# A change to a kernel

A Trainium2 kernel in raw Bass. Each change is traced through the code before it is run; then its result is given, and at the end why.

## The inputs

From the reference program:

~~~python
D_MODEL = 2048
BATCH = 1
SEQ = 256
DEPTH = 2
MEM_LEN = 256
HEAD_DIM = 128
MIX_W = D_MODEL
MEM_HEADS = 4
MEM_W = MEM_HEADS * HEAD_DIM
POOL_W = MIX_W - MEM_W
POOL_WINDOWS = (2, 4, 8, 16)
POOL_GROUPS = len(POOL_WINDOWS)
POOL_GC = POOL_W // POOL_GROUPS
NSA_W = MIX_W - MEM_W
NSA_HEADS = NSA_W // HEAD_DIM
NSA_KV_HEADS = 4
NSA_GROUP = NSA_HEADS // NSA_KV_HEADS
NSA_KV_W = NSA_KV_HEADS * HEAD_DIM
CMP_LEN = 32
CMP_STRIDE = 16
CMP_HID = 256
SEL_LEN = 64
SEL_TOPK = 16
WINDOW = 512
Q_CHUNK = 32
ROT_DIM = HEAD_DIM // 4
ROPE_THETA = 500000.0
NORM_EPS = 1e-6
FORCE_SCORE = 1e4
NEG_INF = -1e30
DEPTH_2 = 1
CHUNK = 64
Q_BLOCK = 128
HEAD_DIM_2 = 64
N_HEADS_DIFF = D_MODEL // (4 * HEAD_DIM_2)
N_HEADS_SB = D_MODEL // (4 * HEAD_DIM_2)
N_HEADS_CH = D_MODEL // (4 * HEAD_DIM_2)
DIFF_WIDTH = N_HEADS_DIFF * 2 * HEAD_DIM_2
SB_WIDTH = N_HEADS_SB * HEAD_DIM_2
CH_WIDTH = N_HEADS_CH * HEAD_DIM_2
MIX_WIDTH = DIFF_WIDTH + SB_WIDTH + CH_WIDTH
LEFT_CHUNKS = 8
def setup_inputs(seed=0):
    out = dict(first_inputs(seed))
    for name, value in second_inputs(seed + 1).items():
        if name != "x":
            out[name + "_2"] = value
    return out
def setup_inputs(seed=0):
    import zlib
    import numpy as np
    out = dict(_drawn_inputs(seed))
    spreads = {}
    factors = {'mem_norm_g': 8.0,
     'kv_norm_g': 5.76,
     'lambda_q2_2': 8.0,
     'lambda_k2_2': 7.136,
     'diff_subln_2': 2.77,
     'sb_norm_2': 2.828,
     'ch_norm_2': 2.772,
     'conv_b_2': 7.008,
     'cmp_pe': 5.885,
     'lambda_q1_2': 64.0,
     'lambda_k1_2': 8.0,
     'ffn_norm_2': 3.381}
    for name, (base, spread) in spreads.items():
        noise = np.random.default_rng([zlib.crc32(name.encode()), seed]).standard_normal(out[name].shape)
        drawn = base * np.exp(spread * noise) if base else spread * noise
        out[name] = jnp.asarray(drawn.astype(out[name].dtype))
    for name, factor in factors.items():
        out[name] = (out[name] * factor).astype(out[name].dtype)
    return out
~~~

## The kernel

This version passes the check below. Parts that the changes do not touch are left out, as marked.

~~~python
from contextlib import ExitStack
import math
import numpy as np
import concourse.bass as bass
from concourse import mybir
F32 = mybir.dt.float32
F32R = mybir.dt.float32r
I32 = mybir.dt.int32
BF16 = mybir.dt.bfloat16
ALU = mybir.AluOpType
ACT = mybir.ActivationFunctionType
AX = mybir.AxisListType
D = 2048
T = 256
# ... lines 15 to 19 left out
SHIFT = 8
# ... lines 21 to 48 left out
def constants():
    c = [np.zeros((128, w), np.float32) for w in (NCON, NCON2, NCON3)]
    def put(n, a):
        which = 1 if n in ("blk", "tri", "sbn", "sbm") else 2 if n in ("dd", "chm") else 0
# ... lines 53 to 76 left out
    half = 16
# ... lines 78 to 96 left out
def mem_piece(j):
    return [f"l_mem{n}" for n, (a, b) in enumerate(MEMP) if a <= j < b][0]
# ... lines 99 to 101 left out
    for _ in range(2):
# ... lines 103 to 113 left out
class Waits:
    def __init__(self, e, sems):
        self.e, self.sems, self.met = e, sems, {}
    def wait_ge(self, name, value):
        if self.met.get(name, 0) < value:
            self.e.wait_ge(self.sems[name], value)
            self.met[name] = value
class Side:
    def __init__(self):
        self.on = []
# ... lines 124 to 135 left out
    for _ in range(n):
        yield
    yield from steps
class Plan:
    def __init__(self, A):
        self.A = A
        self.units, self.end, self.bank, self.out, self.half, self.zb = [], {}, {}, {}, {}, []
# ... lines 143 to 145 left out
    def unit(self, ap, n, shift=0):
        self.units.append((ap, n, shift))
    def take(self, tile):
        self.bank[tile] = ("g", self.takes % 2)
        self.takes += 1
    def close(self, tile, by="out"):
# ... lines 152 to 166 left out
    def pair(self, tile, name, u0=0):
# ... lines 168 to 176 left out
    def group(self, tiles, name):
        for i, tile in enumerate(tiles):
            if i < 2:
                self.take(tile)
            else:
                self.bank[tile] = ("t", i - 2)
        for u in range(8):
            self.unit(self.A[name][u], 1024)
            if u >= 6:
                self.close(tiles[2 * u - 12])
                self.close(tiles[2 * u - 11])
            self.step()
# ... lines 189 to 211 left out
def plan(A):
    P = Plan(A)
# ... lines 214 to 238 left out
    P.between = P.compress()
# ... lines 240 to 247 left out
    for _ in P.between:
# ... lines 249 to 273 left out
    for hv in range(2):
        first = 22 * hv
        if hv == 0:
            P.group([(n, j) for j in range(2) for n in ("wg", "wu")], "gu")
            first = 2
# ... lines 279 to 286 left out
class Memory:
    def __init__(self, nc, ctx):
        def alloc(stack, name, shape, dt=F32):
            return stack.enter_context(nc.sbuf_tensor("s_" + name, shape, dt))
        def fix(name, shape, dt=F32):
            return alloc(ctx, name, shape, dt)
        self.ST = fix("stage", [128, NS, UW])
# ... lines 294 to 296 left out
        self.WH, self.WL = self.W[:, :, 0, :], self.W[:, :, 1, :]
        self.X = fix("x", [128, KT, T])
        self.C = fix("cons", [128, NCON])
        self.V = fix("vec", [128, NVEC])
# ... lines 301 to 310 left out
        self.EPS = fix("eps", [128, 4])
# ... lines 312 to 320 left out
        self.PSG = [ctx.enter_context(nc.psum_tensor(f"psg{i}", [128, 512], F32)) for i in range(2)]
# ... lines 322 to 326 left out
        self.RH = alloc(to2, "rh", [128, 2, KT, T], F32R)
# ... lines 328 to 337 left out
        self.MEM = alloc(l00, "mem", [128, KT, T])
# ... lines 339 to 404 left out
    def vec(self, n, j):
        return self.V[:, VEC[n] + j:VEC[n] + j + 1]
# ... lines 407 to 414 left out
    def staged(self, c, n):
        s = self.ST[:, c % NS, 0:n]
        return s.rearrange("p (k c) -> p k c", k=KT) if n == KT * 36 else s
    def hid(self, part):
        return self.HT[:, part, :, :].rearrange("p a (h n) -> p a h n", h=4)[:, :, :, 0:16]
    def product(self, bank):
        return self.PSG[bank[1]] if bank[0] == "g" else self.PST[:, bank[1], :]
def result(P, M, t, q):
    i, last = NORM["fin"] % 2, P.bank[("wd", 1), KT - 1][1]
# ... lines 424 to 429 stand in the diff
    w, side, done = Waits(e, S), Side(), [0]
    held = {}
    ident, ones = M.con("ident", 128), M.ONE[:, :]
    def vacant(*banks):
        for b in banks:
            if b in held:
                w.wait_ge(*held[b])
    def unit():
        done[0] += 1
        side.tick()
    def three(o, wh, wl, x, first, last):
        xh, xl = x
        e.matmul(o, wh, xh, start=first, stop=False)
        e.matmul(o, wh, xl, start=False, stop=False)
        return e.matmul(o, wl, xh, start=False, stop=last)
    def ready(name, base=0):
        return lambda k: w.wait_ge(name + "l", base + k + 1)
# ... lines 447 to 454 stand in the diff
            xh, xx, _ = x(k0 + kk)
            begin, end = first and kk == 0, last and kk == nk - 1
            e.matmul(o, M.WH[:, r, ws], xx, start=begin, stop=False)
            m = e.matmul(o[:, T:2 * T], M.WL[:, r, ws], xh, start=False, stop=end)
        m.then_inc(S["units"], 1)
    def tile(t, x, ready, sizes=(8, 8), k0=0, mw=128):
        bank = P.bank[t]
        vacant(bank)
        held[bank] = P.out[t]
        k = k0
        for n, nk in enumerate(sizes):
            b_unit(M.product(bank)[0:mw, :], nk, k, n == 0, n == len(sizes) - 1, x, ready, mw)
            k += nk
# ... lines 468 to 482 stand in the diff
            for k, p, n in steps:
                ws = slice(128 * n, 128 * n + 128)
                if k == 0:
                    vacant(P.bank[tiles[p]])
                    held[P.bank[tiles[p]]] = P.out[tiles[p]]
                if u in (0, 6, 7) or p == 0:
# ... lines 489 to 499 stand in the diff
                hook()
            unit()
    def pair(t, x, ready):
        banks = [P.bank[t, i] for i in range(2)]
        vacant(banks[0])
        for u in range(8):
            c = done[0]
            r = c % NR
            w.wait_ge("wl", c + 1)
            steps = [(kk, i) for i in range(2) for kk in range(2)] if u in (0, 7) else [(kk, i) for kk in range(2) for i in range(2)]
            for n, (kk, i) in enumerate(steps):
# ... lines 511 to 514 left out
                xh, _, xl = x(k)
                ts, ws = slice(128 * i, 128 * i + 128), slice(SHIFT + 512 * kk, SHIFT + 512 * kk + 512)
                o = M.product(banks[i])
                e.matmul(o[:, :], xh[:, ts], M.WH[:, r, ws], start=(k == 0), stop=False)
                e.matmul(o[:, :], xh[:, ts], M.WL[:, r, ws], start=False, stop=False)
                m = e.matmul(o[:, :], xl[:, ts], M.WH[:, r, ws], start=False, stop=(k == 15))
                if u == 7 and n == 1:
                    m.then_inc(S["half"], 1)
            m.then_inc(S["units"], 1)
            unit()
        for i in range(2):
            held[banks[i]] = P.out[t, i]
    def residual(name, x, ready, order=(0, 1), early=4, sizes=(8, 8)):
        at = [sum(sizes[:m]) for m in range(len(sizes))]
        for n, m in enumerate(order):
# ... lines 530 to 533 left out
    def norm_rows(n, parts):
        i = NORM[n]
        vacant(("o", i % 2))
        for p, (mat, acc) in enumerate(parts):
            m = e.matmul(M.PSO[i % 2][:, 0:T], mat, acc, start=(p == 0), stop=(p == len(parts) - 1))
        m.then_inc(S["nr_mm"], 1)
        held["o", i % 2] = ("nr_dve", 3 * i + 1)
    def norm_cols(n, parts):
        i = NORM[n]
        vacant(("o", i % 2))
        for t in range(2):
            for p, (mat, acc) in enumerate(parts):
                m = e.matmul(M.PSO[i % 2][:, t:t + 1], acc[:, t * 128:t * 128 + 128], mat[:, 0:1], start=(p == 0), stop=(p == len(parts) - 1))
        m.then_inc(S["nr_mm"], 1)
        held["o", i % 2] = ("nr_dve", 3 * i + 1)
    def transposes(n, srcs, pieces):
        vacant(("t", 0), ("t", 1))
        for h, src in enumerate(srcs):
# ... lines 552 to 554 left out
        held["t", 0] = held["t", 1] = ("at_pt", n + 1)
    def token_rows(n, ticks):
        for _ in range(ticks):
# ... lines 558 to 560 left out
        w.wait_ge("eps", 5)
        w.wait_ge("nr_dg", i + 1)
        for t in range(2):
            m = e.matmul(M.PSO[i % 2][:, t * 128:t * 128 + 128], ones, M.NW[:, t * 128:t * 128 + 128], start=True, stop=True)
        m.then_inc(S["nr_mm"], 1)
        held["o", i % 2] = ("nr_rb", i + 1)
    def lam():
        for _ in range(14):
# ... lines 569 to 571 left out
        e.matmul(M.PSO[0][:, 0:2], ones[0:64, :], M.LAM[:, 4:6], start=True, stop=True).then_inc(S["lam_mm"], 1)
        held["o", 0] = ("lam_act", 1)
    def mem_head(l, j):
        n = HEAD[f"mem{l}"] + j
        q, mk, mv = ((M.QM0, M.MK0, M.MV0), (M.QM1, M.MK1, M.MV1))[l]
# ... lines 577 to 582 left out
        for t in range(2):
            m = e.matmul(M.PSS[:, j % 2, t * T:t * T + T], q[:, j, t * 128:t * 128 + 128], mk[:, j, :], start=True, stop=True)
        m.then_inc(S["at_s"], 1)
        held["s", j % 2] = ("at_ex", n + 1)
        for _ in range(4):
# ... lines 588 to 598 left out
        held["o", j % 2] = ("y_w", YAT[f"mem{l}"] + j + 1)
    def pool_group(g):
        for i in range(3):
            tile(("z", 3 * g + i), H0, ready("h0"))
        for a, nt in ((0, 2), (2, 1)):
            c = done[0]
            r = c % NR
            w.wait_ge("wl", c + 1)
            w.wait_ge("rpl", g + 1)
            for i in range(a, a + nt):
                bank = ("t", 0) if i == 2 else ("o", i)
                o = M.PST[:, 0, 0:T] if i == 2 else M.PSO[i][:, 0:T]
                vacant(bank)
                for k in range(3):
                    ws = slice(((i - a) * 3 + k) * 128, ((i - a) * 3 + k + 1) * 128)
                    m = three(o, M.WH[:, r, ws], M.WL[:, r, ws], (M.RP[g % 2][:, 0, k, :], M.RP[g % 2][:, 1, k, :]), k == 0, k == 2)
                if i == 0:
                    m.then_inc(S["wp0"], 1)
                held[bank] = ("y_w", YAT["pool"] + 3 * g + i + 1)
# ... lines 618 to 620 left out
            unit()
    def kv_cols():
        yield
        norm_cols("kv_c", [(ones, M.ACC[0][:, :])])
    def compress():
        for v in range(2):
# ... lines 627 to 629 left out
            for m in range(8):
                c = done[0]
                r = c % NR
                w.wait_ge("wl", c + 1)
                w.wait_ge("zbl", 8 * v + m + 1)
                zb = M.ZB[m % 3]
                for i in range(4):
                    ws = slice(i * 256, i * 256 + 256)
# ... lines 638 to 655 left out
            w.wait_ge("wl", c + 1)
            w.wait_ge("htl", v + 1)
            vacant(("o", 0))
            for k in range(2):
                ws = slice(k * 128, k * 128 + 128)
# ... lines 661 to 672 left out
    def gate_tile():
        bank = P.bank["gate"]
        vacant(bank)
        held[bank] = P.out["gate"]
        c = done[0]
        r = c % NR
        w.wait_ge("wl", c + 1)
# ... lines 680 to 712 left out
    def nsa_head(h):
# ... lines 714 to 724 left out
        for _ in range(4):
# ... lines 726 to 738 left out
        for i, vv in enumerate((M.VS, M.VW)):
            vs = slice(g * 128, g * 128 + 128)
# ... lines 741 to 743 left out
        held["o", h % 2] = ("y_w", YAT["nsa"] + h + 1)
    def eff_norms():
        yield
        parts = [(ones, M.ACC[1][:, :]), (M.OEPS[:, :], M.ACC[0][:, :])]
        norm_cols("eff_c", parts)
        yield
        norm_rows("eff_a", [(ones, M.ACC[0][:, :])])
# ... lines 751 to 754 left out
    def ch_pair(p):
# ... lines 756 to 758 left out
        for hh in range(2):
            rows = slice(64 * hh, 64 * hh + 64)
# ... lines 761 to 764 left out
        held["s", 0] = held["s", 1] = ("ch_bias", p + 1)
        for _ in range(4):
# ... lines 767 to 774 left out
        held["t", 0] = held["t", 1] = ("l2_pt", p + 1)
# ... lines 776 to 782 left out
        for hh in range(2):
            rows, vs = slice(64 * hh, 64 * hh + 64), slice((2 * p + hh) * 64, (2 * p + hh) * 64 + 64)
# ... lines 785 to 787 left out
        held["o", p % 2] = ("y_w", YAT["ch"] + p + 1)
# ... lines 789 to 791 left out
    def sb_pair(p):
# ... lines 793 to 796 left out
        for hh in range(2):
            rows = slice(64 * hh, 64 * hh + 64)
# ... lines 799 to 802 left out
        held["s", 0] = held["s", 1] = ("sb_max", p + 1)
        for _ in range(6):
# ... lines 805 to 809 left out
        for hh in range(2):
            t = M.PST[:, hh, :]
            e.matmul(t[:, 0:256], tri, sc[:, hh, 0:256], start=True, stop=False)
            e.matmul(t[:, 128:256], ones, sc[:, hh, 256:384], start=False, stop=True)
            m = e.matmul(t[:, 256:384], tri, sc[:, hh, 256:384], start=True, stop=True)
        m.then_inc(S["sb_cum"], 1)
        held["t", 0] = held["t", 1] = ("sb_log", p + 1)
# ... lines 817 to 823 left out
        for hh in range(2):
            rows, vs = slice(64 * hh, 64 * hh + 64), slice((2 * p + hh) * 64, (2 * p + hh) * 64 + 64)
# ... lines 826 to 828 left out
        held["o", n % 2] = ("y_w", YAT["sb"] + p + 1)
        yield
        head_norm(n, M.con2("blk", 128), 64)
    def diff_head(h):
# ... lines 833 to 839 left out
        for q, (a, b) in enumerate(CSEG):
            for c in range(2):
                rows = slice(64 * c, 64 * c + 64)
                m = e.matmul(M.PSS[:, c, a:b], qa[rows, 0, 128 * q:128 * q + 128], qa[rows, 1, 0:b - a], start=False, stop=q == 1)
        m.then_inc(S["l2_s"], 1)
        held["s", 0] = held["s", 1] = ("l2_ex", 5 + h)
        for _ in range(5):
# ... lines 847 to 853 left out
        held["t", 0] = held["t", 1] = ("l2_pt", 5 + h)
# ... lines 855 to 858 left out
        vacant(("o", n % 2))
        ob, vs = M.PSO[n % 2], slice(h * 128, h * 128 + 128)
        e.matmul(ob[:, 0:T], M.VA[:, 0, vs], M.PT2[:, 0:256], start=True, stop=False)
        e.matmul(ob[:, 128:T], M.VA[:, 1, vs], M.PT2[:, 256:384], start=False, stop=True).then_inc(S["l2_o"], 1)
        held["o", n % 2] = ("y_w", YAT["diff"] + h + 1)
        yield
        head_norm(n, ones, 128)
# ... lines 866 to 872 stand in the diff
    group([("mk", 1, j) for j in range(4)], Y, ready("m1"))
    pair(("mv", 1), Y, ready("m1"))
    for j in range(4):
        tile(("qm", 0, j), H, ready("h0"))
    def u_group(g):
        for i in range(3):
            tile(("u", 3 * g + i), H, ready("h0"))
    u_group(0)
    for j in range(4):
        tile(("zm", 0, j), H, ready("h0"))
# ... lines 883 to 887 left out
    def y0(k):
        w.wait_ge("y_lo", YAT["pool"] + k + 1 if k < 12 else YAT["mem0"] + k - 11)
# ... lines 890 to 894 left out
    def kv_hook():
        w.wait_ge("sqk", KT)
        norm_rows("kv", [(ones, M.ACC[0][:, :])])
        side.start(kv_cols())
    group([("kc", j) for j in range(4)], H, ready("kv"), kv_hook)
    side.start(compress())
    for j in range(4):
        tile(("vc", j), H, ready("kv"))
    for n in ("ks", "kw"):
        for j in range(4):
            tile((n, j), H, ready("kv"))
    pair("vs", H, ready("kv"))
    pair("vw", H, ready("kv"))
# ... lines 908 to 924 left out
    residual("wo1", H, y1, early=8)
    def eff_hook():
        w.wait_ge("sqc1", KT)
        w.wait_ge("sqc2", KT)
        norm_rows("eff", [(ones, M.ACC[1][:, :]), (M.OEPS[:, :], M.ACC[0][:, :])])
        side.start(eff_norms())
    group([("qc", j) for j in range(4)], Y, ready("hc"), eff_hook)
# ... lines 932 to 948 left out
    residual("wo2", H, y2, (1, 0), 12)
    def ffn_hook():
        w.wait_ge("sqf", KT)
        norm_rows("ffn", [(ones, M.ACC[0][:, :])])
    for hv in range(2):
        first = 22 * hv
        if hv == 0:
            group([(n, j) for j in range(2) for n in ("wg", "wu")], Y, ready("hf"), ffn_hook)
            first = 2
        for j in range(first, 22 * hv + 22):
# ... lines 959 to 967 left out
    def sums(acc, begin):
        for t in range(2):
            m = e.matmul(M.PSO[NORM["fin"] % 2][:, t:t + 1], acc[:, 128 * t:128 * t + 128], ones[:, 0:1], start=begin and t == 0, stop=not begin and t == 1)
        return m
    last = P.bank[("wd", 1), KT - 1]
# ... lines 973 to 986 left out
def scalar_program(e, S, P, M):
    w, side, done = Waits(e, S), Side(), [0]
    def split():
        c = done[0]
        if c >= NTOT:
            return
        done[0] += 1
        _, n, shift = P.units[c]
        w.wait_ge(f"st{c % NS}", 16 * (c // NS + 1))
        if c >= NR:
            w.wait_ge("units", c - NR + 1)
        e.activation(M.weights(c, 0, n, shift), M.staged(c, n), ACT.Copy).then_inc(S["wh"], 1)
    def nxt(n=1):
        for _ in range(n):
            side.tick()
            split()
    def tables():
        e.preload_act_table_set("natural_log_exp_and_others")
    def high(R, j, src, gain, name):
        e.activation(R[:, 0, j, :], src, ACT.Copy, scale=gain).then_inc(S[name + "h"], 1)
    def rsqrt(n, dst, src, eps):
        i = NORM[n]
        w.wait_ge("nr_mm", i + 1)
        e.activation(dst, src, ACT.Ln, scale=1.0 / D, bias=M.EPS[:, eps:eps + 1]).then_inc(S["nr_act"], 1)
        w.wait_ge("nr_act", 2 * i + 1)
        e.activation(dst, dst, ACT.Exp, scale=-0.5).then_inc(S["nr_act"], 1)
    def norm_rows(n, rb, eps):
        rsqrt(n, M.RB[rb][:, :], M.PSO[NORM[n] % 2][:, 0:T], eps)
    def norm_cols(n, rc, eps):
        rsqrt(n, M.RC[rc][:, :], M.PSO[NORM[n] % 2][:, 0:2], eps)
    def v_tile(t, dst, rc):
        w.wait_ge("units", P.end[t, 1])
        e.activation(dst, M.product(P.bank[t, 1])[:, :], ACT.Copy, scale=M.RC[rc][:, 1:2]).then_inc(S["out_act"], 1)
# ... lines 1020 to 1024 left out
    def put_y(y, R, j):
        w.wait_ge("y_w", y + 1)
        e.activation(R[:, 0, j, :], M.YT[y % 2][:, :], ACT.Copy).then_inc(S["y_hi"], 1)
    def silu(*t):
        i = ZAT[t]
        yield
        w.wait_ge(*P.out[t])
        if i >= 2:
            w.wait_ge("z_d", i - 1)
# ... lines 1034 to 1043 stand in the diff
    def mem1():
        for j in range(KT):
            high(M.RY, j, M.MEM[:, j, :], M.vec("mg1", j), "m1")
            yield
    def token_norm(n, rc, ticks):
        i = NORM[n]
        for _ in range(ticks):
            yield
# ... lines 1052 to 1059 left out
        w.wait_ge("eps", 5)
# ... lines 1061 to 1064 left out
        for _ in range(4):
            yield
        w.wait_ge("nr_mm", i + 1)
        e.activation(M.RB[i][:, :], M.PSO[i % 2][:, 0:T], ACT.Copy).then_inc(S["nr_rb"], 1)
    def x_high():
        w.wait_ge("units", P.end[("mv", 0), 1])
        for j in range(KT):
            w.wait_ge(f"l_x{j // 4}", 16)
            high(M.RH, j, M.X[:, j, :], M.vec("ng0", j), "h0")
            yield
    def setup():
        for _ in range(6):
# ... lines 1077 to 1079 left out
        for _ in range(6):
# ... lines 1081 to 1088 left out
    def mem_head(l, j):
# ... lines 1090 to 1101 left out
        for _ in range(3):
# ... lines 1103 to 1106 left out
        e.activation(pt[j % 2][:, 0:512], M.PST[:, 0, :], ACT.Copy).then_inc(S["at_pt"], 1)
        yield
        yield
        put_y(YAT[f"mem{l}"] + j, (M.RY, M.RH)[l], 12 + j)
    def rp_split(g):
# ... lines 1112 to 1114 left out
        e.activation(M.RP[g % 2][:, 0, :, :], M.PP[(1, 0, 1, 0)[g]][:, :, :], ACT.Copy).then_inc(S["rph"], 1)
# ... lines 1116 to 1132 left out
    def h1_high(a, b):
        for j in range(a, b):
            high(M.RY, j, M.X[:, j, :], M.vec("ng1", j), "h1")
            yield
    def compress():
        def zb(v, m):
# ... lines 1139 to 1143 left out
            elif v:
                w.wait_ge("units", P.zb[7])
            for i in range(4):
                l = 4 * m + i
                x = e.activation(M.zb(m, 0, i), Z[:, :, l:l + 16 * 14 + 1:16], ACT.Identity, bias=M.vec("pe", 32 * v + l))
# ... lines 1149 to 1154 left out
        for v in range(2):
            for m in range(8):
                if m + 2 < 8:
                    zb(v, m + 2)
                split()
# ... lines 1160 to 1175 left out
            e.activation(M.hid(0), M.ET[v][:, 128:256].rearrange("p (a h n) -> p a h n", a=2, h=4), ACT.Copy).then_inc(S["hth"], 1)
# ... lines 1177 to 1192 left out
    def cmp_copies():
# ... lines 1194 to 1196 left out
        e.activation(pf[:, 512:768], M.PST[:, 1, 0:256], ACT.Copy).then_inc(S["pct"], 1)
    def nsa_head(h):
# ... lines 1199 to 1209 left out
        for _ in range(3):
# ... lines 1211 to 1213 left out
        e.activation(M.PT1[h % 2][:, :].rearrange("p (a b) -> p a b", a=2), M.PST[:, :, 0:384], ACT.Copy).then_inc(S["at_pt"], 1)
        for _ in range(3):
            yield
        put_y(YAT["nsa"] + h, M.RH, h)
# ... lines 1218 to 1230 left out
    def head_rsqrt(n, dim, eps):
# ... lines 1232 to 1235 left out
        e.activation(r, M.PSO[n % 2][:, T:2 * T], ACT.Ln, scale=1.0 / dim, bias=M.EPS[:, eps:eps + 1]).then_inc(S["hn_act"], 1)
        w.wait_ge("hn_act", 2 * n + 1)
        e.activation(r, r, ACT.Exp, scale=-0.5).then_inc(S["hn_act"], 1)
    def ch_pair(p):
# ... lines 1240 to 1242 left out
        for t, (a, b) in enumerate(CSEG):
# ... lines 1244 to 1247 left out
        for _ in range(3):
# ... lines 1249 to 1252 left out
        e.activation(M.PT2[:, :].rearrange("p (a b) -> p a b", a=2), M.PST[:, :, 0:384], ACT.Copy).then_inc(S["l2_pt"], 1)
# ... lines 1254 to 1260 left out
        put_y(YAT["ch"] + p, M.RH, 12 + p)
    def sb_pair(p):
# ... lines 1263 to 1275 left out
        for _ in range(4):
# ... lines 1277 to 1286 left out
        put_y(YAT["sb"] + p, M.RH, 8 + p)
    def diff_head(h):
# ... lines 1289 to 1294 left out
        for t, (a, b) in enumerate(CSEG):
# ... lines 1296 to 1299 left out
        for _ in range(4):
# ... lines 1301 to 1303 left out
        e.activation(M.PT2[:, 0:384], M.PST[:, 0, 0:384], ACT.Copy).then_inc(S["l2_pt"], 1)
# ... lines 1305 to 1313 left out
        put_y(YAT["diff"] + h, M.RH, h)
    def hidden(j):
# ... lines 1316 to 1320 left out
        e.activation(M.CV[j % 2][:, :], M.GG[j % 2][:, :], ACT.Identity, scale=M.vec("cw2", j), bias=M.vec("cb", j)).then_inc(S["ff_c"], 1)
# ... lines 1322 to 1329 left out
        e.activation(M.HID[:, 0, i, :], M.HH[j % 2][:, :], ACT.Copy).then_inc(S["hidh"], 1)
    def times_g(j):
# ... lines 1332 to 1336 left out
        e.activation(M.X[:, j, :], M.X[:, j, :], ACT.Copy, scale=M.vec("fin2g", j)).then_inc(S["xg"], 1)
# ... lines 1338 to 1340 left out
                nxt()
                if n == order - 1:
                    post(j)
        for j in range(early, KT):
            nxt(units)
            post(j)
    for half, name in enumerate(("st_a", "st0")):
# ... lines 1348 to 1369 stand in the diff
    v_pair(("mv", 0), M.MV0[:, 1, :], 0, "mem_c")
    side.start(x_high())
    side.start(setup())
    side.start(token_norm("x_c", 1, 7))
    nxt(8)
    v_pair(("mv", 1), M.MV1[:, 1, :], 0, "mem_c")
    nxt(8)
# ... lines 1377 to 1387 left out
    def post_kv(j):
        w.wait_ge(*P.out["wo0", j])
        w.wait_ge("units", P.end["z", 11])
        high(M.RH, j, M.X[:, j, :], M.vec("kvg", j), "kv")
# ... lines 1392 to 1423 left out
    def post_c(j):
# ... lines 1425 to 1434 left out
        e.activation(M.ZT[j % 2][:, :], M.X[:, j, :], ACT.Square, scale=M.vec("fing", j)).then_inc(S["sqg"], 1)
# ... lines 1436 to 1454 left out
    def post_f(j):
        w.wait_ge(*P.out["wo2", j])
        w.wait_ge("units", P.end["ka", 7])
        high(M.RY, j, M.X[:, j, :], M.vec("ffng", j), "hf")
    residual("wo2", post_f, early=12)
    for hv in range(2):
        first = 22 * hv
        if hv == 0:
# ... lines 1463 to 1468 left out
            first = 2
        for j in range(first, 22 * hv + 22):
# ... lines 1471 to 1481 left out
    for q in range(4):
        w.wait_ge("turned", 2 * q + 1)
        e.activation(M.OT[:, 0, 512 * q:512 * q + 512], result(P, M, 0, q), ACT.Copy, scale=M.RC[1][:, 0:1]).then_inc(S["fin_act"], 1)
# ... lines 1485 to 1490 left out
def vector_program(e, S, P, M):
    w, side, done, chained = Waits(e, S), Side(), [0], [0]
    def split():
        c = done[0]
        if c >= NTOT:
            return
        done[0] += 1
        _, n, shift = P.units[c]
        w.wait_ge("wh", c + 1)
        e.tensor_tensor(M.weights(c, 1, n, shift), M.staged(c, n), M.weights(c, 0, n, shift), ALU.subtract).then_inc(S["wl"], 1)
    def nxt(n=1):
        for _ in range(n):
            side.tick()
            split()
# ... lines 1505 to 1509 left out
    def low(R, j, src, gain, name):
        w.wait_ge(name + "h", j + 1)
        e.scalar_tensor_tensor(R[:, 1, j, :], src, gain, R[:, 0, j, :].bitcast(F32), ALU.mult, ALU.subtract).then_inc(S[name + "l"], 1)
# ... lines 1513 to 1520 left out
    def norm_rows(n, rb, eps):
        refine(n, M.RB[rb][:, :], M.PSO[NORM[n] % 2][:, 0:T], M.NW[:, :], EPV[eps] * D)
    def norm_cols(n, rc, eps):
        refine(n, M.RC[rc][:, :], M.PSO[NORM[n] % 2][:, 0:2], M.CW[:, 0:2], EPV[eps] * D)
    def normed(n):
        w.wait_ge("nr_dve", 3 * NORM[n] + 3)
    def whole(t):
        w.wait_ge("units", P.end[t])
        return M.product(P.bank[t])
# ... lines 1530 to 1538 left out
    def tiles(name, n, dst, scale, rb):
# ... lines 1540 to 1543 left out
    def v_pair(t, dst, rc, n, ahead=2):
        nxt(8 - ahead)
        normed(n)
        w.wait_ge("half", P.half[t])
        e.tensor_scalar(dst, M.product(P.bank[t, 0])[:, :], M.RC[rc][:, 0:1], None, ALU.mult).then_inc(S["out"], 1)
# ... lines 1549 to 1561 left out
            dst = M.ZS0[t[1] % 4] if t[0] == "z" else M.ZS1[t[1] % 4]
        e.scalar_tensor_tensor(dst[:, :], M.ET[i % 2][:, :], 1.0, M.ZT[i % 2][:, :], ALU.add, ALU.mult).then_inc(S["z_d"], 1)
    def gate(rb, *t):
        nxt()
        i = ZAT[t]
        if i >= 2:
            w.wait_ge("z_d", i - 1)
        scaled(t, M.ZT[i % 2][:, :], 0.5, rb)
# ... lines 1570 to 1584 stand in the diff
            yield
        w.wait_ge("sqt", 2 * i + 2)
        e.tensor_reduce(M.CSM[:, i, :], M.CSQ[:, i, :, :], AX.X, ALU.add).then_inc(S["csm"], 1)
        yield
        yield
        refine(n, M.RC[rc][:, :], M.CSM[:, i, :], M.CW[:, 0:2], EPV[0] * D)
        normed(n)
# ... lines 1592 to 1599 left out
        for _ in range(5):
# ... lines 1601 to 1606 left out
    def x_low():
        for j in range(KT):
            low(M.RH, j, M.X[:, j, :], M.vec("ng0", j), "h0")
            yield
    def trig(shift):
# ... lines 1612 to 1617 left out
        chain(e.tensor_scalar(pk, pk, BIG, None, ALU.subtract))
        yield
        for n, c in enumerate(tau_parts()):
# ... lines 1621 to 1631 left out
    def setup():
# ... lines 1633 to 1650 left out
        chain(e.tensor_scalar(M.LV[:, 2:3], M.LV[:, 1:2], LAM0, None, ALU.subtract))
        link()
        e.tensor_tensor(M.LV[:, 3:4], M.LV[:, 2:3], M.LV[:, 0:1], ALU.subtract).then_inc(S["lam"], 1)
# ... lines 1654 to 1668 left out
        for _ in range(3):
# ... lines 1670 to 1681 left out
    def pool_y(g, i):
# ... lines 1683 to 1685 left out
        e.scalar_tensor_tensor(put(YAT["pool"] + t), b, M.vec("pscale", t), M.ZS0[t % 4][:, :], ALU.mult, ALU.mult).then_inc(S["y_w"], 1)
# ... lines 1687 to 1703 left out
    def residual(name, post, order=(0, 1), early=4, units=2, begin=None):
        for n, m in enumerate(order):
            for j in range(early):
                last = n == len(order) - 1
                if n == 0 and begin:
                    begin(j)
# ... lines 1710 to 1746 left out
    def compress():
# ... lines 1748 to 1760 left out
        for v in range(2):
# ... lines 1762 to 1784 left out
            e.tensor_tensor(M.hid(1), hs.rearrange("p (a h n) -> p a h n", a=2, h=4), M.hid(0).bitcast(F32), ALU.subtract).then_inc(S["htl"], 1)
# ... lines 1786 to 1809 left out
    def cmp_softmax():
# ... lines 1811 to 1822 left out
        for t in range(2):
            x = e.tensor_tensor(cv[:, t, :, 0:15], cv[:, t, :, 0:15], st[:, t, :].unsqueeze(2).broadcast_to([128, 12, 15]), ALU.subtract)
# ... lines 1825 to 1855 left out
        for _ in range(4):
# ... lines 1857 to 1860 left out
    def eff_norms():
# ... lines 1862 to 1868 left out
        for j in range(KT):
            w.wait_ge("hcl", j + 1)
            e.scalar_tensor_tensor(M.X[:, j, :], M.X[:, j, :], M.vec("fing", j), M.RB[0][:, :], ALU.mult, ALU.mult).then_inc(S["x2"], 1)
# ... lines 1872 to 1879 left out
    def ch_pair(p):
# ... lines 1881 to 1895 left out
        for _ in range(6):
            yield
        finish_head(p, M.vec("chn", p), 1.0)
    def sb_pair(p):
# ... lines 1900 to 1903 left out
        for _ in range(4):
# ... lines 1905 to 1915 left out
        e.tensor_tensor(s2[:, :, :], s2[:, :, :], M.PST[:, :, 0:384], ALU.subtract).then_inc(S["sb_log"], 1)
        for _ in range(5):
            yield
        finish_head(n, M.vec("sbn", p), 1.0)
    def diff_head(h):
# ... lines 1921 to 1937 left out
        for t, (p, q) in enumerate(CSEG):
            x = e.scalar_tensor_tensor(sc[:, 0, p:q], sc[:, 0, p:q], sv[:, 12 + 2 * t:13 + 2 * t], sc[:, 1, p:q], ALU.mult, ALU.add)
        x.then_inc(S["df_w"], 1)
        for _ in range(4 if h == 7 else 6):
            yield
        finish_head(8 + h, M.vec("subln", 0), 1.0 - LAM0)
    def hidden(j):
# ... lines 1945 to 1948 left out
        e.scalar_tensor_tensor(cv[:, 1:T], gg[:, 0:T - 1], M.vec("cw1", j), cv[:, 1:T], ALU.mult, ALU.add).then_inc(S["ff_v"], 1)
        w.wait_ge("ff_v", 2 * j + 1)
        e.scalar_tensor_tensor(cv[:, 2:T], gg[:, 0:T - 2], M.vec("cw0", j), cv[:, 2:T], ALU.mult, ALU.add).then_inc(S["ff_v"], 1)
        yield
        yield
        w.wait_ge("ff_s", j + 1)
        w.wait_ge(*P.out["wu", j])
        if j >= 2:
            w.wait_ge("hidl", j - 1)
        e.tensor_tensor(M.HH[j % 2][:, :], M.UU[j % 2][:, :], cv[:, :], ALU.mult).then_inc(S["ff_h"], 1)
    mem0(0)
    first(0)
# ... lines 1961 to 1976 stand in the diff
        summed(("mk", 0, j), M.MK0[:, j, :]).then_inc(S["out"], 1)
        if j % 2:
            nxt()
    v_pair(("mv", 0), M.MV0[:, 0, :], 0, "mem_c")
    side.start(x_low())
    side.start(setup())
    side.start(token_norm("x_c", 1, 9))
    nxt(6)
    for j in range(4):
        scaled(("mk", 1, j), M.MK1[:, j, :], None, 0)
# ... lines 1987 to 2002 left out
    def post_kv(j):
        low(M.RH, j, M.X[:, j, :], M.vec("kvg", j), "kv")
# ... lines 2005 to 2016 left out
    tiles("vc", 4, M.VC, None, 0)
    for r, (n, K) in enumerate((("ks", M.KS), ("kw", M.KW))):
# ... lines 2019 to 2053 left out
    def post_c(j):
        w.wait_ge("gfa", 1)
        low(M.RY, j, M.X[:, j, :], M.GFA[:, j:j + 1], "hc")
    def begin_1(j):
        w.wait_ge("sqk", KT)
    residual("wo1", post_c, early=8, begin=begin_1)
# ... lines 2060 to 2068 left out
    tiles("kcc", 4, M.KCC, None, 1)
# ... lines 2070 to 2072 left out
    tiles("qb", 4, M.QB, 0.125, 1)
    tiles("kb", 4, M.KB, None, 1)
# ... lines 2075 to 2079 left out
    for h in range(8):
        if h >= 3:
            w.wait_ge("l2_s", 9 + h - 3)
        for c, (n, scale) in enumerate((("qa", 0.125), ("ka", None))):
# ... lines 2084 to 2087 left out
    def post_f(j):
        low(M.RY, j, M.X[:, j, :], M.vec("ffng", j), "hf")
    def begin_2(j):
        w.wait_ge("x2", j + 1)
    residual("wo2", post_f, (1, 0), 12, begin=begin_2)
# ... lines 2093 to 2101 left out
    for hv in range(2):
        first = 22 * hv
        if hv == 0:
# ... lines 2105 to 2112 left out
            first = 2
# ... lines 2114 to 2136 left out
def pool_program(e, S, P, M):
# ... lines 2138 to 2140 left out
        for _ in range(n):
# ... lines 2142 to 2162 left out
    def put_y(y, R, j):
        w.wait_ge("y_hi", y + 1)
        e.tensor_tensor(R[:, 1, j, :], M.YT[y % 2][:, :], R[:, 0, j, :].bitcast(F32), ALU.subtract).then_inc(S["y_lo"], 1)
# ... lines 2166 to 2173 left out
        for _ in range(4):
            yield
        put_y(YAT[f"mem{l}"] + j, (M.RY, M.RH)[l], 12 + j)
    def windows(g):
# ... lines 2178 to 2195 left out
        e.tensor_tensor(dst[:, :, :], dst[:, :, :], ub[:, :, :], ALU.subtract).then_inc(S["win"], 1)
    def rp_split(g):
        w.wait_ge("rph", g + 1)
        w.wait_ge("win", g + 1)
        e.tensor_tensor(M.RP[g % 2][:, 1, :, :], M.PP[(1, 0, 1, 0)[g]][:, :, :], M.RP[g % 2][:, 0, :, :].bitcast(F32), ALU.subtract).then_inc(S["rpl"], 1)
# ... lines 2201 to 2210 left out
        for _ in range(5):
# ... lines 2212 to 2214 left out
        for _ in range(5):
# ... lines 2216 to 2228 left out
    def ch_pair(p):
# ... lines 2230 to 2234 left out
        for _ in range(7):
            yield
        put_y(YAT["ch"] + p, M.RH, 12 + p)
    def sb_pair(p):
        sc = M.SC2[(4 + 2 * p) % 3]
        for _ in range(4):
# ... lines 2241 to 2245 left out
        for _ in range(8):
            yield
        put_y(YAT["sb"] + p, M.RH, 8 + p)
    def diff_head(h):
# ... lines 2250 to 2254 left out
        normalize([(sc[:, 1, a:b], sv[:, 13 + 2 * t:14 + 2 * t]) for t, (a, b) in enumerate(CSEG)], "l2_nm")
        for _ in range(5 if h == 7 else 8):
            yield
        put_y(YAT["diff"] + h, M.RH, h)
    def hidden(j):
        i = j % 22
        for _ in range(5):
            yield
        w.wait_ge("hidh", j + 1)
        e.tensor_tensor(M.HID[:, 1, i, :], M.HH[j % 2][:, :], M.HID[:, 0, i, :].bitcast(F32), ALU.subtract).then_inc(S["hidl"], 1)
# ... lines 2265 to 2274 left out
    e.memset(M.ONE[:, :], 1.0).then_inc(S["eps"], 1)
    for i in range(3):
        e.memset(M.EPS[:, i:i + 1], EPV[i]).then_inc(S["eps"], 1)
    e.memset(M.OEPS[:, :], EPV[0]).then_inc(S["eps"], 1)
# ... lines 2279 to 2349 left out
    for hv in range(2):
        first = 22 * hv
        if hv == 0:
# ... lines 2353 to 2356 left out
            first = 2
        for j in range(first, 22 * hv + 22):
            tick()
            side.start(hidden(j))
            ticks(3)
        def post(j, hv=hv):
            if hv and j < KT - 1:
                w.wait_ge(*P.out[("wd", 1), j])
                square(M.ACC[1][:, :], j, M.X[:, j, :], "sql")
# ... lines 2366 to 2372 stand in the diff
            return
        issued[0] += 1
        ap, n, _ = P.units[c]
        if c >= NS:
            w.wait_ge("wl", c - NS + 1)
        e.dma_start(M.ST[:, c % NS, 0:n], ap).then_inc(S[f"st{c % NS}"], 16)
    def memory(n):
        a, b = MEMP[n]
        e.dma_start(M.MEM[:, a:b, :], A["mem"][:, a:b, :]).then_inc(S[f"l_mem{n}"], 16)
# ... lines 2382 to 2390 stand in the diff
    memory(4)
    weights()
    memory(5)
    e.dma_start(M.V[:, 16:NVEC], A["vec"][:, 16:NVEC]).then_inc(S["l_vec"], 16)
    weight_units(4)
    e.dma_start(M.C[:, :], A["con"]).then_inc(S["l_con"], 16)
    weights()
# ... lines 2398 to 2406 left out
    while issued[0] < P.end["wo1", KT - 1] + 9:
# ... lines 2408 to 2412 left out
    while issued[0] < NTOT:
        weights()
    for q in range(4):
        for t, name in enumerate(("fin_act", "fin_dve")):
# ... lines 2417 to 2421 left out
        P = plan(A)
        assert len(P.units) == NTOT, len(P.units)
        S = Sems(nc, ctx)
        M = Memory(nc, ctx)
# ... lines 2426 to 2455 left out
def layout(i):
# ... lines 2457 to 2465 left out
    A["vec"] = np.ascontiguousarray(np.concatenate(
# ... lines 2467 to 2473 left out
    for l in range(2):
        w = i["w_mem_kv"][l]
        A[f"mk{l}"] = g_pack(w[:, :512])
# ... lines 2477 to 2513 left out
~~~

## The check

Each version is built for the chip and then run in the instruction-level simulator with its race detector on. The run must end, and the outputs must be finite and agree with the reference within bounds. A version can fail by a data race, a semaphore race, a deadlock, NaN or inf, wrong values, a read of memory that it has not written, or a refusal by the build. The simulator fills memory that was never written with NaN and refuses most reads of bytes that still belong to an earlier tile.

## Change 1, to the kernel above

~~~diff
--- before.py
+++ after.py
@@ -424,6 +424,7 @@
     banks = (M.PSS[:, 0, :], M.PSS[:, 1, :], M.PST[:, 0, :], M.PST[:, 1, :], M.PSO[1 - i][:, :], M.PSG[1 - last][:, :],
              M.PSG[last][:, :], M.PSO[i][:, :])
     return banks[2 * q + t]
+FIRST = {n: (n + "_a", n, n + "_b", n) for n in ("wh", "wl")}
 def both(R):
     return lambda k: (R[:, 0, k, :], R[:, :, k, :], R[:, 1, k, :])
 def tensor_program(e, S, P, M):
@@ -447,8 +448,7 @@
     def b_unit(o, nk, k0, first, last, x, ready, mw=128):
         c = done[0]
         r = c % NR
-        if c:
-            w.wait_ge("wl", c + 1)
+        w.wait_ge("wl", c + 1)
         for kk in range(nk):
             ws = slice(kk * mw, kk * mw + mw)
             ready(k0 + kk)
@@ -468,15 +468,33 @@
             if n == len(sizes) - 1:
                 assert done[0] + 1 == P.end[t], t
             unit()
-    def group(tiles, x, ready, hook=None):
-        for u in range(8):
+    def begin(tiles, x, ready):
+        for k in range(4):
+            c, half = k // 2, k % 2
+            if k == 0:
+                for t in tiles:
+                    held[P.bank[t]] = P.out[t]
+            ready(k)
+            xh, xx, _ = x(k)
+            w.wait_ge(FIRST["wh"][k], 1 + k // 3)
+            for p, t in enumerate(tiles):
+                ws = slice(512 * half + 128 * p, 512 * half + 128 * p + 128)
+                e.matmul(M.product(P.bank[t])[:, :], M.WH[:, c, ws], xx, start=k == 0, stop=False)
+            w.wait_ge(FIRST["wl"][k], 1 + k // 3)
+            for p, t in enumerate(tiles):
+                ws = slice(512 * half + 128 * p, 512 * half + 128 * p + 128)
+                m = e.matmul(M.product(P.bank[t])[:, T:2 * T], M.WL[:, c, ws], xh, start=False, stop=False)
+            if half:
+                m.then_inc(S["units"], 1)
+                unit()
+    def group(tiles, x, ready, hook=None, u0=0):
+        for u in range(u0, 8):
             c = done[0]
             r = c % NR
-            if c:
-                w.wait_ge("wl", c + 1)
+            w.wait_ge("wl", c + 1)
             if u >= 6:
                 steps = [(12 + n % 4, 2 * u - 12 + n // 4, n) for n in range(8)]
-            elif u or not c:
+            elif u:
                 steps = [(2 * u + n // 4, n % 4, n) for n in range(8)]
             else:
                 steps = [(kk, p, 4 * kk + p) for p in (2, 3, 0, 1) for kk in range(2)]
@@ -489,11 +507,7 @@
                     ready(k)
                 o = M.product(P.bank[tiles[p]])
                 xh, xx, _ = x(k)
-                if c == 0:
-                    w.wait_ge("wh" if n >= 4 else "wh_a", 1)
                 e.matmul(o[:, :], M.WH[:, r, ws], xx, start=k == 0, stop=False)
-                if c == 0:
-                    w.wait_ge("wl" if n >= 4 else "wl_a", 1)
                 m = e.matmul(o[:, T:2 * T], M.WL[:, r, ws], xh, start=False, stop=k == 15)
             m.then_inc(S["units"], 1)
             if hook is not None and u == 3:
@@ -866,7 +880,12 @@
     H, Y = both(M.RH), both(M.RY)
     H0 = H
     side.start(token_rows("mem_c", 15))
-    group([("mk", 0, j) for j in range(4)], H, ready("m0"))
+    w.wait_ge("eps", 1)
+    for _ in range(12):
+        e.matmul(M.PSG[0][:, 0:128], ones, ones, start=True, stop=True)
+    tiles = [("mk", 0, j) for j in range(4)]
+    begin(tiles, H, ready("m0"))
+    group(tiles, H, ready("m0"), u0=2)
     pair(("mv", 0), H, ready("m0"))
     side.start(lam())
     side.start(token_rows("x_c", 13))
@@ -1034,10 +1053,11 @@
         if i >= 16:
             w.wait_ge("htl", 2)
         e.activation(M.ET[i % 2][:, :], M.ZT[i % 2][:, :], ACT.Tanh).then_inc(S["z_t"], 1)
-    def first(half):
-        done[0], ws = 1, slice(512 * half, 512 * half + 512)
-        w.wait_ge(("st_a", "st0")[half], 16)
-        e.activation(M.WH[:, 0, ws], M.ST[:, 0, ws], ACT.Copy).then_inc(S[("wh_a", "wh")[half]], 1)
+    def first(k):
+        c, ws = k // 2, slice(512 * (k % 2), 512 * (k % 2) + 512)
+        done[0] = c + 1
+        w.wait_ge(("st_a", "st0", "st_b", "st1")[k], 16)
+        e.activation(M.WH[:, c, ws], M.ST[:, c, ws], ACT.Copy).then_inc(S[FIRST["wh"][k]], 1)
     def mem0(j):
         w.wait_ge(mem_piece(j), 16)
         high(M.RH, j, M.MEM[:, j, :], M.vec("mg0", j), "m0")
@@ -1348,22 +1368,22 @@
         ws = slice(512 * half, 512 * half + 512)
         e.dma_start(M.ST[:, 0, ws], P.units[0][0][:, ws]).then_inc(S[name], 16)
     tables()
+    first(0)
     w.wait_ge("l_vec0", 16)
-    mem0(0)
-    first(0)
     mem0(1)
     first(1)
     mem0(2)
+    first(2)
     mem0(3)
+    first(3)
     split()
     mem0(4)
     mem0(5)
-    split()
     side.start(token_norm("mem_c", 0, 9))
     for j in range(6, KT, 2):
+        nxt()
         mem0(j)
         mem0(j + 1)
-        nxt()
     w.wait_ge("l_vec", 16)
     side.start(mem1())
     nxt(3)
@@ -1570,15 +1590,23 @@
         side.start(silu(*t))
         nxt()
     def mem0(j):
-        low(M.RH, j, M.MEM[:, j, :], M.vec("mg0", j), "m0")
+        if j == 0:
+            w.wait_ge("l_vec0", 16)
+            w.wait_ge(mem_piece(0), 16)
+            e.tensor_scalar(M.RH[:, 0, 0, :], M.MEM[:, 0, :], M.vec("mg0", 0), None, ALU.mult).then_inc(S["m0a"], 1)
+            w.wait_ge("m0a", 1)
+        else:
+            w.wait_ge("m0h", j)
+        e.scalar_tensor_tensor(M.RH[:, 1, j, :], M.MEM[:, j, :], M.vec("mg0", j), M.RH[:, 0, j, :].bitcast(F32), ALU.mult, ALU.subtract).then_inc(S["m0l"], 1)
     def mem1():
         for j in range(KT):
             low(M.RY, j, M.MEM[:, j, :], M.vec("mg1", j), "m1")
             yield
-    def first(half):
-        done[0], ws = 1, slice(512 * half, 512 * half + 512)
-        w.wait_ge(("wh_a", "wh")[half], 1)
-        e.tensor_tensor(M.WL[:, 0, ws], M.ST[:, 0, ws], M.WH[:, 0, ws], ALU.subtract).then_inc(S[("wl_a", "wl")[half]], 1)
+    def first(k):
+        c, ws = k // 2, slice(512 * (k % 2), 512 * (k % 2) + 512)
+        done[0] = c + 1
+        w.wait_ge(FIRST["wh"][k], 1 + k // 3)
+        e.tensor_tensor(M.WL[:, c, ws], M.ST[:, c, ws], M.WH[:, c, ws], ALU.subtract).then_inc(S[FIRST["wl"][k]], 1)
     def token_norm(n, rc, ticks):
         i = NORM[n]
         for _ in range(ticks):
@@ -1961,16 +1989,17 @@
     mem0(1)
     first(1)
     mem0(2)
+    first(2)
     mem0(3)
+    first(3)
     split()
     mem0(4)
     mem0(5)
-    split()
     side.start(mem_norm())
     for j in range(6, KT, 2):
+        nxt()
         mem0(j)
         mem0(j + 1)
-        nxt()
     side.start(mem1())
     nxt()
     for j in range(4):
@@ -2366,7 +2395,7 @@
         residual(post, 3, 2, 3)
     side.drain()
 def sync_program(e, S, P, M, A, out):
-    w, issued = Waits(e, S), [1]
+    w, issued = Waits(e, S), [2]
     def weights():
         c = issued[0]
         if c >= NTOT:
@@ -2382,9 +2411,14 @@
     def weight_units(n):
         for _ in range(n):
             weights()
+    memory(0)
     e.dma_start(M.V[:, 0:16], A["vec"][:, 0:16]).then_inc(S["l_vec0"], 16)
-    for n in range(3):
-        memory(n)
+    memory(1)
+    for half, name in enumerate(("st_b", "st1")):
+        ws = slice(512 * half, 512 * half + 512)
+        e.dma_start(M.ST[:, 1, ws], P.units[1][0][:, ws]).then_inc(S[name], 16)
+        if half == 0:
+            memory(2)
     weights()
     memory(3)
     weights()
~~~

### Trace

1. Hunks in order.
- FIRST maps chunk k to ("wh_a","wh","wh_b","wh"), and likewise for "wl".
- `b_unit` and `group` lose `if c:`. `begin` handles the first four k of the first group, using ring slots 0 and 1 and four PSUM banks. `group` gains `u0`.
- The TensorE start gains a wait on "eps" and 12 matmuls into `M.PSG[0]`.
- Scalar `first(k)` covers units 0 and 1 in halves. Scalar `mem0(0)` is dropped, one `split()` is dropped, and the loop's `nxt()` moves ahead of its `mem0` calls.
- Vector `mem0(0)` writes both halves of RH and uses the new "m0a". `first` and the loop change as on the scalar side.
- Sync starts `issued` at 2 and loads unit 1 as "st_b" and "st1".

2. Do the "wh" and "wl" counts still match units? Wait values `1 + k // 3` are 1, 1, 1, 2 for k=0..3. Scalar increments wh_a to 1, wh to 1, wh_b to 1, wh to 2. `done[0] = c + 1` ends at 2, so the next `split` takes c=2. Vector's split then waits wh>=3, which only scalar's third "wh" increment gives. Vector mirrors this on wl: 1 for unit 0, 2 for unit 1, 3 for unit 2. `group` at u=2 has c=2 and waits wl>=3. The numbers agree.

3. Does each half reach TensorE under its own name? k=2 reads `M.WH[:, 1, 0:512]` after wh_b>=1 and the WL half after wl_b>=1. k=3 reads columns 512:1024 after wh>=2 and wl>=2. Scalar's writes are each preceded by st_a, st0, st_b or st1 at 16. The st_b and st1 DMAs cover the two halves of `M.ST[:, 1, ...]` from `P.units[1][0]`. Every byte has one writer and a wait.

4. Can "st1" be met by two different DMAs? Unit 1's second half is its first 16. The next user of slot 1 is c=NS+1, issued only after wl>=2. That increment comes from vector's `first(3)`, which waited wh>=2, after scalar waited st1>=16. So the second 16 follows the first wait, and later splits want 16*(c//NS+1), as before. The refill also needs `first(2)` to have read its half: VectorE is a strict FIFO, and `first(3)`, which raises wl to 2, is behind it. Slot 0's refill needs wl>=1, raised by `first(1)` behind `first(0)`.

5. Is the layout in `begin` that of the packed weights? The old u=0 and u=1 steps were `(2 * u + n // 4, n % 4, n)` at columns 128n. For k=3, p=2: u=1, n=6, column 768. `begin` gives c=1, half=1, 512+256=768. For k=0, p=0 both give column 0 of slot 0. `group(u0=2)` resumes with k=4 and ends with `stop=k == 15`. Thus k runs 0..15 once per tile.

6. PSUM accumulation: at k=0 each of four tiles issues `start=True` over the full 512 columns, `xx` being `R[:, :, k, :]`. Plan gives the first two tiles "g" banks and the next two ("t",0) and ("t",1): four banks. The Trainium skill's PSUM page says a first matmul clears the written bits of its whole bank on the quadrants it writes, and two groups open at once in one bank and quadrant would break if both use `start=True`. Here no two share one, and the T:2T WL matmul adds onto the columns the first wrote.

7. The 12 warm-up matmuls hit `M.PSG[0][:, 0:128]`, and the first tile's bank is ("g", 0). Their values are left behind, but the tile's first matmul has `start=True` over all 512 columns and overwrites. TensorE matmuls start and complete in program order per the Trainium skill's TensorE page. Nobody else has used PSG[0] yet, and `held` is empty, so the missing `vacant` has nothing to wait for. `held` is set at k==0 for all four tiles, so later users wait on P.out.

8. Is `ones` written before these? The pool's first printed "eps" increment is `e.memset(M.ONE[:, :], 1.0)`, and three EPS columns plus OEPS make five, the value others wait for. So "eps">=1 is ONE. A later memset cannot complete before it, since each Q7 core finishes its share of one instruction before the next and completion needs all eight. Shapes fit: ones as stationary operand yields 128 rows elsewhere, and `ones[:, 0:1]` already serves as a moving operand.

9. RH[:, 0, 0] has moved to VectorE. It waits l_vec0 and the piece holding j=0, writes, increments m0a, waits m0a>=1, then reads it for the low part. The Trainium skill's VectorE page warns that a same-engine read after write needs a semaphore; `w.wait_ge("m0a", 1)` supplies it. `tensor_scalar` with a [P,1] pointer scalar in SBUF is legal and matches the call form in `v_pair`. Scalar now raises m0h to j after `high` for j, so `wait_ge("m0h", j)` is exact: 1 for j=1, 15 for j=15. m0l still counts j+1, and `ready("m0")` wants k+1. No printed line outside `mem0` waits on m0h; omitted ones cannot be checked.

10. Scalar's later `x_high` overwrites RH only after `units` reaches the end of ("mv",0). TensorE consumed m0l before those units, so vector's RH writes are ordered ahead of it.

11. Deadlock at the start? Scalar `first(0)` needs only its own st_a DMA. Sync issues memory(0), V, memory(1), st_b, memory(2), st1 without waiting. Vector's `mem0(0)` needs the first two; `first(0)` needs wh_a. Neither scalar call waits for vector. Sync's c=2, 3 and 4 surround memory(3) and memory(4). NS is left out, but slot 1 implies NS>=2, so c=2 asks at most wl>=1, which needs j up to 1 only.

12. Deadlock from moving `nxt()`? Scalar splits: c=2 after mem0(3), c=3 before mem0(6), c=7 before mem0(14). Split c needs unit c-NR finished. Slot 1 implies NR>=2, so c=7 needs at most unit 5, whose steps use k=10 and 11, already past. Units 6 and 7, which need k=15, are asked for only later. Total splits by loop end are still 8 on both engines. Ticks number five in the loop as before, each one `mem0` pair earlier; vector's `mem_norm` body is left out, so what it awaits by tick five is not checkable. TensorE calls `unit()` twice in `begin` and six times in `group`, eight as before.

13. Removed waits: `if c:` guarded only c=0, which now goes through `begin`; later units have c>=2. The branch `elif u:` keeps the old path for later groups, where c is nonzero. FIRST is at module level. New semaphores are wh_b, wl_b, st_b, m0a; `Sems(nc, ctx)` takes no list of names and its body is left out.

14. Weighing: no fault found in the printed lines. The riskiest new access is vector's read-back of RH[:, 0, 0], closed by `w.wait_ge("m0a", 1)`. Remaining doubt lies in the unseen `Sems` and `mem_norm`. The forecast is a pass.

Verdict before the run: it passes the check (chance of passing: 88 in 100).

### Result

The version passed the check. It also gave the right result on a Trainium2 chip.

## Why change 1 passed

A near version failed with a semaphore race:

~~~text
SemaphoreRace: Activation (I-12698) increments semaphore 179:q_m0h from 1 to 2 and is not ordered after DVE (I-16053)'s wait for it >= 1, which can be met by DVE (I-16051) (incremented it to 1) and also by this update: on hardware the wait may pass after either.
~~~

From that version to this one (the hunks that bear on the fault; 9 others are left out):

~~~diff
--- before.py
+++ after.py
@@ -1349,19 +1369,20 @@
         e.dma_start(M.ST[:, 0, ws], P.units[0][0][:, ws]).then_inc(S[name], 16)
     tables()
+    first(0)
     w.wait_ge("l_vec0", 16)
-    first(0)
     mem0(1)
     first(1)
     mem0(2)
+    first(2)
     mem0(3)
+    first(3)
     split()
     mem0(4)
     mem0(5)
-    split()
     side.start(token_norm("mem_c", 0, 9))
     for j in range(6, KT, 2):
+        nxt()
         mem0(j)
         mem0(j + 1)
-        nxt()
     w.wait_ge("l_vec", 16)
     side.start(mem1())
@@ -1570,13 +1591,21 @@
         nxt()
     def mem0(j):
-        low(M.RH, j, M.MEM[:, j, :], M.vec("mg0", j), "m0")
+        if j == 0:
+            w.wait_ge("l_vec0", 16)
+            w.wait_ge(mem_piece(0), 16)
+            e.tensor_scalar(M.RH[:, 0, 0, :], M.MEM[:, 0, :], M.vec("mg0", 0), None, ALU.mult).then_inc(S["m0a"], 1)
+            w.wait_ge("m0a", 1)
+        else:
+            w.wait_ge("m0h", j)
+        e.scalar_tensor_tensor(M.RH[:, 1, j, :], M.MEM[:, j, :], M.vec("mg0", j), M.RH[:, 0, j, :].bitcast(F32), ALU.mult, ALU.subtract).then_inc(S["m0l"], 1)
     def mem1():
         for j in range(KT):
             low(M.RY, j, M.MEM[:, j, :], M.vec("mg1", j), "m1")
             yield
-    def first(half):
-        done[0], ws = 1, slice(512 * half, 512 * half + 512)
-        w.wait_ge(("wh_a", "wh")[half], 1)
-        e.tensor_tensor(M.WL[:, 0, ws], M.ST[:, 0, ws], M.WH[:, 0, ws], ALU.subtract).then_inc(S[("wl_a", "wl")[half]], 1)
+    def first(k):
+        c, ws = k // 2, slice(512 * (k % 2), 512 * (k % 2) + 512)
+        done[0] = c + 1
+        w.wait_ge(FIRST["wh"][k], 1 + k // 3)
+        e.tensor_tensor(M.WL[:, c, ws], M.ST[:, c, ws], M.WH[:, c, ws], ALU.subtract).then_inc(S[FIRST["wl"][k]], 1)
     def token_norm(n, rc, ticks):
         i = NORM[n]
@@ -1956,7 +1985,4 @@
             w.wait_ge("hidl", j - 1)
         e.tensor_tensor(M.HH[j % 2][:, :], M.UU[j % 2][:, :], cv[:, :], ALU.mult).then_inc(S["ff_h"], 1)
-    w.wait_ge("l_vec0", 16)
-    w.wait_ge(mem_piece(0), 16)
-    e.tensor_scalar(M.RH[:, 0, 0, :], M.MEM[:, 0, :], M.vec("mg0", 0), None, ALU.mult).then_inc(S["m0h"], 1)
     mem0(0)
     first(0)
~~~

The riskiest change moves the j=0 high half of RH from ScalarE to VectorE, which then reads it back. The Trainium skill's VectorE page says a same-engine read after write is not safe without a semaphore, so a wait is needed. It must be one that cannot be met before that write is done.

The near version had VectorE increment `S["m0h"]` after its `tensor_scalar`, while ScalarE, starting at `mem0(1)`, also incremented `m0h`. The message names the Activation increment from 1 to 2, which nothing orders after the DVE wait for `>= 1`. That wait can be met by DVE's own increment "and also by this update". If ScalarE incremented first, the wait would be met with VectorE's write unfinished, and `scalar_tensor_tensor` could read stale bytes. That outcome is inferred; not run on a chip.

The passing version gives the write its own semaphore. `.then_inc(S["m0a"], 1)` is its only printed increment, and `w.wait_ge("m0a", 1)` follows. In the printed lines `m0h` is then raised by ScalarE alone, once per j from 1, so the other branch waits `w.wait_ge("m0h", j)`: 1 for j=1, 15 for j=15. Each wait has one possible source. The rule about a wait that several increments can meet comes from the message; the need for a wait comes from the skill page.

The trace in hindsight. Step 9 decided it: it follows the write, `m0a`, the read-back, and the shifted `m0h` counts, with ScalarE as the raiser. It justifies the wait by the read-after-write rule but does not ask whether a second engine could raise the same semaphore with nothing ordering that increment after the write or the wait, which is the near version's fault.

Step 7's bank ("g", 0) rests on the initial `takes`, which is left out. Steps 11 and 12 assume only NS>=2 and NR>=2, and step 11 does not check c=3 and c=4. Steps 12 to 14 leave `Sems` and `mem_norm` open; the pass settles, for this build and run, that the new names resolve and the moved ticks do not deadlock. The chip run gave the right result too.

To carry over. When one item of a counted series moves to another engine, check whether its completion raises the series' semaphore while the old engine's increments are ordered neither after it nor after the wait for it: if so, give it its own, and shift the remaining wait values by one.
